# A change to a kernel

A Trainium2 kernel in raw Bass. Each change is traced through the code before it is run; then its result is given, and at the end why.

## The inputs

From the reference program:

~~~python
D_MODEL = 1024
BATCH = 1
SEQ = 256
DEPTH = 2
DEC_BATCH = 1
DEC_SEQ = 64
PAST_LEN = 512
CHUNK = 64
N_MLSTM_LAYERS = (DEPTH + 1) // 2
N_POOL_LAYERS = DEPTH // 2
MLSTM_HEADS = 4
MLSTM_HEAD_DIM = D_MODEL // MLSTM_HEADS
POOL_WINDOWS = (2, 4, 8, 16)
POOL_GROUP = D_MODEL // len(POOL_WINDOWS)
POOL_STATE = max(POOL_WINDOWS) - 1
N_MEM = 256
XATTN_HEADS = 4
XATTN_HEAD_DIM = D_MODEL // XATTN_HEADS
PEER_HEADS = 8
PEER_N_KEYS = 128
PEER_EXPERTS = PEER_N_KEYS * PEER_N_KEYS
PEER_QUERY_DIM = 256
PEER_HALF = PEER_QUERY_DIM // 2
PEER_TOPK = 16
PEER_BLOCK = 256
EPS = 1e-6
kernel_name = "streaming_mlstm_pool_peer_step"
F32 = jnp.float32
_drawn_inputs = setup_inputs
def setup_inputs(seed: int = 0) -> dict:
    key = jax.random.key(seed)
    ks = iter(jax.random.split(key, 40))
    D, H, dh = D_MODEL, MLSTM_HEADS, MLSTM_HEAD_DIM
    def nrm(shape, scale=1.0):
        return jax.random.normal(next(ks), shape, F32) * scale
    def gain(shape):
        return 1.0 + 0.02 * jax.random.normal(next(ks), shape, F32)
    return {
        "x_prompt": nrm((BATCH, SEQ, D)),
        "x_sample": nrm((DEC_BATCH, DEC_SEQ, D)),
        "state_mlstm_C": nrm((N_MLSTM_LAYERS, DEC_BATCH, H, dh, dh), 0.1),
        "state_mlstm_n": nrm((N_MLSTM_LAYERS, DEC_BATCH, H, dh), 0.1),
        "state_mlstm_m": nrm((N_MLSTM_LAYERS, DEC_BATCH, H)),
        "state_pool": nrm((N_POOL_LAYERS, DEC_BATCH, POOL_STATE, D)),
        "cache_mem_k": nrm((DEPTH, DEC_BATCH, N_MEM, XATTN_HEADS, XATTN_HEAD_DIM)),
        "cache_mem_v": nrm((DEPTH, DEC_BATCH, N_MEM, XATTN_HEADS, XATTN_HEAD_DIM)),
        "mem_prompt": nrm((BATCH, N_MEM, D)),
        "g_mix": gain((DEPTH, D)),
        "w_mlstm_in": nrm((N_MLSTM_LAYERS, D, 4 * D + 2 * H), D ** -0.5),
        "b_mlstm_i": nrm((N_MLSTM_LAYERS, H), 0.1),
        "b_mlstm_f": jnp.linspace(3.0, 6.0, H, dtype=F32)[None, :] + nrm((N_MLSTM_LAYERS, H), 0.1),
        "g_mlstm_head": gain((N_MLSTM_LAYERS, D)),
        "w_mlstm_out": nrm((N_MLSTM_LAYERS, D, D), D ** -0.5),
        "w_pool": nrm((N_POOL_LAYERS, len(POOL_WINDOWS), POOL_GROUP, POOL_GROUP), POOL_GROUP ** -0.5),
        "s_pool": gain((N_POOL_LAYERS, D)),
        "g_xattn": gain((DEPTH, D)),
        "g_mem": gain((DEPTH, D)),
        "w_xq": nrm((DEPTH, D, D), D ** -0.5),
        "w_xk": nrm((DEPTH, D, D), D ** -0.5),
        "w_xv": nrm((DEPTH, D, D), D ** -0.5),
        "w_xo": nrm((DEPTH, D, D), D ** -0.5),
        "g_ffn": gain((DEPTH, D)),
        "w_peer_q": nrm((DEPTH, D, PEER_HEADS * PEER_QUERY_DIM), D ** -0.5),
        "peer_keys": nrm((DEPTH, PEER_HEADS, 2, PEER_N_KEYS, PEER_HALF), PEER_HALF ** -0.5),
        "peer_u": nrm((DEPTH, PEER_EXPERTS, D), D ** -0.5),
        "peer_v": nrm((DEPTH, PEER_EXPERTS, D), PEER_HEADS ** -0.5),
        "g_final": gain((D,)),
    }
def setup_inputs(seed=0):
    import zlib
    import numpy as np
    out = dict(_drawn_inputs(seed))
    spreads = {}
    factors = {'s_pool': 2.821, 'g_xattn': 3.929, 'g_mem': 2.836, 'g_final': 2.733}
    for name, (base, spread) in spreads.items():
        noise = np.random.default_rng([zlib.crc32(name.encode()), seed]).standard_normal(out[name].shape)
        drawn = base * np.exp(spread * noise) if base else spread * noise
        out[name] = __import__('jax').numpy.asarray(drawn.astype(out[name].dtype))
    for name, factor in factors.items():
        out[name] = (out[name] * factor).astype(out[name].dtype)
    return out
~~~

## The kernel

This version passes the check below. Parts that the changes do not touch are left out, as marked.

~~~python
from contextlib import ExitStack
import numpy as np
import concourse.bass as bass
import concourse.mybir as mybir
F32, F32R, BF16, U32 = mybir.dt.float32, mybir.dt.float32r, mybir.dt.bfloat16, mybir.dt.uint32
ALU, ACT, AX = mybir.AluOpType, mybir.ActivationFunctionType, mybir.AxisListType
P = 128
D = 1024
KD = D // P
TOK = 320
TILES = ((0, 128), (128, 128), (256, 64))
NP_ = 256
NS = 64
H = 4
DH = D // H
VA = DH + 1
MEM = 256
PH = 8
HP = 2 * PH
NK = 128
TOPK = 16
SLOTS = PH * TOPK
NB = NK
LAG = 56
GB = 20
XU = 4
AHEAD = LAG - GB - XU
UV = (NB - LAG) // 8
GC = 16
NGC = TOK // GC
EPS = 1e-6
NEG = -1e30
POOLW = (2, 4, 8, 16)
POOLST = 15
STAGES = [
# ... lines 36 to 48 left out
DJ, AJ = {}, {}
# ... lines 50 to 54 left out
G_JOBS, U_JOB = (0, 1, 2, 4), 3
GB_UBANKS = (2, 3)
DBANKS = (2, 3, 4, 5)
ABANKS = (0, 1, 6, 7)
WEIGHTS = [("qk", 4), ("vo", 4), ("out", 2), ("memk0", 2), ("memv0", 2), ("xq0", 2), ("xo0", 2), ("pq0", 4),
           ("U0", 64), ("memk1", 2), ("memv1", 2), ("xq1", 2), ("xo1", 2), ("pq1", 4), ("U1", 64)]
WC = {}
# ... lines 62 to 65 left out
def job_after(name, local):
    if name == "qk" or name[:2] == "xq":
        return "d", DJ[name] + 4 * (local + 1)
    if name == "vo":
        return ("d", DJ["v"] + 3 * (local + 1)) if local < 2 else ("a", AJ["o"] + 3 * (local - 1))
    if name[:3] == "mem":
        return "d", DJ[name] + 2 * (local + 1)
    if name[:2] == "pq":
        return "a", AJ[name] + 4 * (local + 1)
    return "d", DJ[name] + 3 * (local + 1)
def by_feature(name):
    return name == "qk" or name[1] == "q"
SPLIT = {}
_lo = _used = 0
_prev = None
for _n, _k in WEIGHTS:
    if _n[0] == "U":
        SPLIT[_n, 0] = _lo, _used, _prev
        _lo, _used, _prev = _lo + 4 * NB, _used + 3 * NB, ("a", AJ["uv" + _n[1]] + NB - LAG)
        continue
    for _i in range(_k):
        SPLIT[_n, _i] = _lo, _used, _prev
        _lo, _used, _prev = _lo + 16, _used + (12 if by_feature(_n) else 15), job_after(_n, _i)
def split_base(l, block):
    return SPLIT[f"pq{l}", 0][0] + 4 * block
def used_base(l, block):
    return SPLIT[f"pq{l}", 0][1] + 3 * block
GAINS = ("mix0", "head", "mem0", "xn0", "fn0", "mix1", "spool", "mem1", "xn1", "fn1", "final")
NORMS = ("mix0", "xn0", "fn0", "mix1", "xn1", "fn1", "final")
def tri():
    return np.where(np.tril(np.ones((P, P), bool)), np.float32(0), np.float32(NEG)).astype(np.float32)
# ... lines 97 to 122 left out
    def __init__(self, eng, sem):
        self.eng, self.sem, self.n, self.i, self.per, self.base = eng, sem, 0, None, 0, 0
    def __call__(self, ins):
        self.n += 1
        ins.then_inc(self.sem, 1)
        self.eng.wait_ge(self.sem, self.n if self.i is None else self.i * self.per + self.n)
    def after(self, back):
        if self.n > back:
            self.eng.wait_ge(self.sem, self.n - back)
    def mark(self, ins):
        self.n += 1
        ins.then_inc(self.sem, 1)
    def restart(self):
        self.after(0)
        self.eng.sem_clear(self.sem)
        self.n = 0
    def loop(self, i, per):
        self.i, self.per, self.base = i, per, self.n
    def done(self, iterations):
        assert self.n - self.base == self.per, (self.n - self.base, self.per)
        self.n, self.i = self.base + iterations * self.per, None
def build(nc, t_in, t_out):
    with ExitStack() as ctx:
        def sb(name, cols, dt=F32):
            return ctx.enter_context(nc.sbuf_tensor(name, [P, cols], dt))
        def sem(name):
            return ctx.enter_context(nc.semaphore(name))
        g_dram = [nc.dram_tensor(f"gates_{l}", (NGC, P, NK // 8, 8 * GC), F32, kind="Internal").ap() for l in range(2)]
# ... lines 151 to 161 left out
        psum = ctx.enter_context(nc.psum_tensor("psum", [P, 8, 512], F32))
        def view(t, off, *dims):
            n = int(np.prod(dims))
            a = t[:, off:off + n]
            if len(dims) == 2:
                return a.rearrange("p (a b) -> p a b", b=dims[1])
            if len(dims) == 3:
                return a.rearrange("p (a b c) -> p a b c", b=dims[1], c=dims[2])
            if len(dims) == 4:
                return a.rearrange("p (a b c d) -> p a b c d", b=dims[1], c=dims[2], d=dims[3])
            return a
# ... lines 173 to 177 left out
        W = [view(w_ring, s * KD * 512, KD, 512) for s in range(2)]
# ... lines 179 to 266 left out
        top_ready, exp_ready, picked_ready, oh_ready = (
            sem(n) for n in ("top_ready", "exp_ready", "picked_ready", "oh_ready"))
        w_hi_ready, w_lo_ready, quarter_used = (sem(n) for n in ("w_hi_ready", "w_lo_ready", "quarter_used"))
        vhi_ready, v_split, p_split, v_summed, acc_emptied, acc_copied = (
            sem(n) for n in ("vhi_ready", "v_split", "p_split", "v_summed", "acc_emptied", "acc_copied"))
# ... lines 272 to 274 left out
        def at(i, per, n):
            return n if i is None else i * per + n
        filled_sem = {"d": d_filled, "a": a_filled}
        def chunk_quarter(name, local, i, q, part):
            raw = W[(WC[name] + local) % 2]
            if by_feature(name):
                return raw[:, 2 * q:2 * q + 2, bass.ds(i * P, P)], wq[:, q, part]
            return raw[:, i * 2 + q // 2, (q % 2) * 2 * P:(q % 2 + 1) * 2 * P], wq_row[:, q, part]
        def lower_group(eng, name, local, i):
            for q in range(4):
                raw, dst = chunk_quarter(name, local, i, q, 1)
                eng.wait_ge(w_hi_ready, i * 4 + (SPLIT[name, local][0] + q + 1))
                eng.tensor_tensor(dst, raw, chunk_quarter(name, local, i, q, 0)[1].bitcast(F32), ALU.subtract
                                  ).then_inc(w_lo_ready, 1)
        def quarter(block, m, q):
            return block[:, 2 * q:2 * q + 2, m * P:(m + 1) * P] if block.shape[-1] == 512 else block[:, m, 2 * q:2 * q + 2, :]
        def x_ready(norm, t):
            if norm == "mix0":
                return x_loaded[t], 16
            if norm in ("xn0", "xn1"):
                return (d_emptied, DJ["out"] + 4 + t) if norm == "xn0" else (pooled, 9 + t + 1)
            if norm in ("fn0", "fn1"):
                return d_emptied, DJ["xo" + norm[2]] + 4 + t
            l = 0 if norm == "mix1" else 1
            return (acc_emptied, 4 * l + 2 * t + 2) if t < 2 else (d_emptied, DJ[f"fold{l}"] + 2)
        @block.sync
        def _(sp):
            for k, (off, rows) in enumerate(TILES):
                src = t_in["x_prompt"][0, off:off + rows] if k < 2 else t_in["x_sample"][0]
                sp.dma_start(x[0:rows, k, :], src).then_inc(x_loaded[k], 16)
            flat = [(n, k) for n, cnt in WEIGHTS for k in range(cnt)]
            def chunk(stage, local, src):
                c = WC[stage] + local
                if c >= 2:
                    name, k = flat[c - 2]
                    sp.wait_ge(w_lo_ready, SPLIT[name, 0][0] + (16 * (k + 1) if name[0] != "U" else 8 * (k + 1)))
                    if name[0] == "U":
                        sp.wait_ge(v_split, NB * (int(name[1]) + 1))
                sp.dma_start(W[c % 2], src).then_inc(w_loaded[c % 2], 16)
            def stage(name, src):
                for k in range(src.shape[0]):
                    chunk(name, k, src[k])
            stage("qk", t_in["w_qk"])
            stage("vo", t_in["w_vo"])
            stage("out", t_in["w_out"])
            for l in range(2):
                if l == 0:
                    sp.wait_ge(state_stored, 64)
                else:
                    sp.wait_ge(p_split, NB)
                    sp.dma_start(wpool, t_in["w_pool"]).then_inc(pool_loaded, 16)
                    sp.dma_start(arena[:, 2048:4352], t_in["bands"]).then_inc(pool_loaded, 16)
                    sp.wait_ge(prefix_clear, 1)
                    sp.dma_start(u[NS:NS + POOLST, 2, :], t_in["state_pool"]).then_inc(prefix_loaded, 16)
                sp.dma_start(memx, t_in["mem_prompt"].rearrange("(b p) d -> p b d", p=P)).then_inc(mem_loaded, 16)
                chunk(f"memk{l}", 0, t_in["w_xk"][l][0])
                sp.dma_start(skT, t_in["cache_kT"][l].rearrange("(b p) m -> p b m", p=P)).then_inc(cache_loaded, 16)
                sp.dma_start(sv_, t_in["cache_v"][l].rearrange("(b p) d -> p b d", p=P)).then_inc(cache_loaded, 16)
                chunk(f"memk{l}", 1, t_in["w_xk"][l][1])
                stage(f"memv{l}", t_in["w_xv"][l])
                stage(f"xq{l}", t_in["w_xq"][l])
                stage(f"xo{l}", t_in["w_xo"][l])
                stage(f"pq{l}", t_in["w_pq"][l])
                U, V = t_in["peer_u"][l], t_in["peer_v"][l]
                for k in range(2):
                    sp.wait_ge(w_lo_ready, split_base(l, 4 * (3 + k)))
                    sp.dma_start(Ublk[k], U[k]).then_inc(w_loaded[k], 16)
                ubase = split_base(l, HP)
                with sp.Fori(0, (LAG - XU) // 4) as i:
                    for s in range(2):
                        sp.wait_ge(w_lo_ready, i * 16 + (ubase + 8 * (s + 1)))
                        sp.dma_start(Ublk[s], U[i * 2 + (2 + s)]).then_inc(w_loaded[s], 16)
                def u_load(i, q):
                    sp.wait_ge(w_lo_ready, i * 32 + (ubase + 4 * LAG + 8 * (q + 1)))
                    sp.dma_start(Ublk[q % 2], U[i * 4 + (LAG // 2 + 2 + q)]).then_inc(w_loaded[q % 2], 16)
                def v_load(i, q):
                    sp.wait_ge(v_split, i * 8 + (NB * l + 2 * q + 2))
                    sp.dma_start(v_raw[q % 2], V[i * 4 + (2 + q)]).then_inc(v_loaded[q % 2], 16)
                def g_load(i):
                    sp.wait_ge(p_split, i * 8 + NB * l)
                    sp.wait_ge(g_loaded, i * 16 + 16 * (16 * l + 1))
                    sp.dma_start(g_ring[:, (i + 1) % 2], g_dram[l][:, :, i + 1].rearrange("c j x -> j c x")
                                 ).then_inc(g_loaded, 16)
                def round_loads(i, u_chunks):
                    for q in range(4):
                        if q < u_chunks:
                            u_load(i, q)
                        v_load(i, q)
                sp.wait_ge(g_stored[0], 16 * (NGC // 2) * (l + 1))
                sp.dma_start(v_raw[0], V[0]).then_inc(v_loaded[0], 16)
                sp.wait_ge(g_stored[1], 16 * (NGC // 2) * (l + 1))
                sp.dma_start(g_ring[:, 0], g_dram[l][:, :, 0].rearrange("c j x -> j c x")).then_inc(g_loaded, 16)
                sp.dma_start(v_raw[1], V[1]).then_inc(v_loaded[1], 16)
                for s in range(2):
                    sp.wait_ge(w_lo_ready, ubase + 4 * (LAG - XU) + 8 * (s + 1))
                    sp.dma_start(Ublk[s], U[LAG // 2 + s]).then_inc(w_loaded[s], 16)
                sp.wait_ge(g_loaded, 16 * (16 * l + 1))
                sp.dma_start(g_ring[:, 1], g_dram[l][:, :, 1].rearrange("c j x -> j c x")).then_inc(g_loaded, 16)
                round_loads(0, 4)
                with sp.Fori(1, UV - 1) as i:
                    g_load(i)
                    round_loads(i, 4)
                g_load(UV - 1)
                round_loads(UV - 1, 2)
                with sp.Fori(UV, 15) as i:
                    g_load(i)
                    round_loads(i, 0)
                for q in range(2):
                    v_load(15, q)
        @block.gpsimd
        def _(pool):
            pool.dma_start(ident, t_in["constants"][:, 0:P]).then_inc(ident_loaded, 16)
            def gain_load(k):
                if k >= 2:
                    sm, v = {"mix0": (u_ready, 3), "head": (y_ready, 12), "mem0": (mu_ready, 2), "xn0": (u_ready, 6),
                             "fn0": (u_ready, 9), "mix1": (u_ready, 12), "spool": (pooled, 12),
                             "mem1": (mu_ready, 4), "xn1": (u_ready, 15)}[GAINS[k - 2]]
                    pool.wait_ge(sm, v)
                pool.dma_start(gain[:, k % 2], t_in["gains"][k].partition_broadcast(P)).then_inc(gain_loaded[k % 2], 16)
            gain_load(0)
            pool.dma_start(wg, t_in["w_gates"]).then_inc(mix_loaded, 16)
            pool.dma_start(b4[0:4, :], t_in["b_gates"]).then_inc(mix_loaded, 16)
            pool.wait_ge(init_done, 1)
            pool.dma_start(cst[:, P:], t_in["constants"][:, P:]).then_inc(tables_loaded, 16)
            pool.dma_start(m0c[:, 2, :], t_in["state_m"].partition_broadcast(P)).then_inc(mix_loaded, 16)
            pool.dma_start(C_aug, t_in["state_Cn"].rearrange("(b p) e -> p b e", p=P)).then_inc(mix_loaded, 16)
            gain_load(1)
            def lower_chunk(name, local, first=0):
                with pool.Fori(first, 4) as i:
                    lower_group(pool, name, local, i)
            for name in ("qk", "vo"):
                for c in range(4):
                    lower_chunk(name, c)
            gain_load(2)
            lower_group(pool, "out", 0, 0)
            pool.wait_ge(d_emptied, DJ["state"] + 16)
            for buf, out in ((C_new, "Cn_p"), (C_aug, "Cn_s")):
                pool.dma_start(t_out[out].rearrange("(b p) e -> p b e", p=P), buf).then_inc(state_stored, 16)
            pool.dma_start(t_out["m_p"], selev[0:1, H:2 * H]).then_inc(state_stored, 16)
            pool.dma_start(t_out["m_s"], selev[0:1, 3 * H:4 * H]).then_inc(state_stored, 16)
            lower_chunk("out", 0, 1)
            gain_load(3)
            lower_chunk("out", 1)
            for l in range(2):
                if l == 0:
                    gain_load(4)
                else:
                    pool.wait_ge(u_ready, 12)
                    pool.dma_start(t_out["pool_p"], u[P - POOLST:P, 1, :]).then_inc(pool_stored, 16)
                    pool.dma_start(t_out["pool_s"], u[NS - POOLST:NS, 2, :]).then_inc(pool_stored, 16)
                    gain_load(7)
                    gain_load(8)
                    gain_load(9)
                pool.wait_ge(d_emptied, DJ[f"memk{l}"] + 4)
                pool.dma_start(t_out["mem_k"][l].rearrange("(b p) d -> p b d", p=P), mk).then_inc(mem_stored, 16)
                pool.wait_ge(d_emptied, DJ[f"memv{l}"] + 4)
                pool.dma_start(t_out["mem_v"][l].rearrange("(b p) d -> p b d", p=P), mv_).then_inc(mem_stored, 16)
                for c in range(2):
                    lower_chunk(f"xq{l}", c)
                pool.wait_ge(d_filled, DJ[f"sc{l}"] + 12)
                pool.dma_start(keysT, t_in["peer_keys"][l]).then_inc(keys_loaded, 16)
                for c in range(2):
                    lower_chunk(f"xo{l}", c)
                if l == 0:
                    gain_load(5)
                    gain_load(6)
                else:
                    gain_load(10)
                def lower_parts(i, per, block, raw, m):
                    for q in range(4):
                        pool.wait_ge(w_hi_ready, at(i, 4 * per, split_base(l, block) + q + 1))
                        pool.tensor_tensor(wq[:, q, 1], quarter(raw, m, q), wq[:, q, 0].bitcast(F32), ALU.subtract
                                           ).then_inc(w_lo_ready, 1)
                with pool.Fori(0, 2) as i:
                    for m in range(8):
                        lower_parts(i, 8, m, W[(WC[f"pq{l}"] + m // 4) % 2], m % 4)
                with pool.Fori(0, AHEAD // 4) as i:
                    for r in range(4):
                        lower_parts(i, 4, HP + r, Ublk[r // 2], r % 2)
                def store_gates(i, r):
                    pool.wait_ge(a_emptied, i * 20 + (AJ[f"gb{l}"] + 5 * r + 5))
                    pool.dma_start(g_dram[l][i * 4 + r], g_stage[r % 2].rearrange("p (a b) t -> p a (b t)", b=8)
                                   ).then_inc(g_stored[r % 2], 16)
                for r in range(4):
                    lower_parts(None, 0, HP + AHEAD + r, Ublk[r // 2], r % 2)
                    if r:
                        store_gates(0, r - 1)
                with pool.Fori(1, 5) as i:
                    for r in range(4):
                        lower_parts(i, 4, HP + AHEAD + r, Ublk[r // 2], r % 2)
                        store_gates(i if r else i - 1, (r - 1) % 4)
                store_gates(4, 3)
                with pool.Fori(0, (NB - LAG + XU) // 4) as i:
                    for r in range(4):
                        lower_parts(i, 4, HP + LAG - XU + r, Ublk[r // 2], r % 2)
            for t, (off, rows) in enumerate(TILES):
                pool.wait_ge(u_ready, 18 + t + 1)
                dst = t_out["y_p"][off:off + rows] if t < 2 else t_out["y_s"]
                pool.dma_start(dst, u[0:rows, t, :]).then_inc(y_stored, 16)
            pool.wait_ge(y_stored, 48)
            pool.wait_ge(mem_stored, 64)
            pool.wait_ge(pool_stored, 32)
            pool.wait_ge(state_stored, 64)
        @block.tensor
        def _(pe):
            def d_bank(n, i=None, per=0):
                if i is None:
                    if n >= 4:
                        pe.wait_ge(d_emptied, n - 3)
                else:
                    assert per % 4 == 0 and n >= 4
                    pe.wait_ge(d_emptied, i * per + (n - 3))
                return psum[:, DBANKS[n % 4], :]
            def a_bank(n, i=None, per=0):
                if i is None:
                    if n >= 4:
                        pe.wait_ge(a_emptied, n - 3)
                else:
                    assert per % 4 == 0 and n >= 4
                    pe.wait_ge(a_emptied, i * per + (n - 3))
                return psum[:, ABANKS[n % 4], :]
            def transposes(stage, src, tiles, n_ready, ready, first=0):
                n = DJ[stage]
                for t, (off, rows) in enumerate(tiles):
                    pe.wait_ge(ready, n_ready + t + 1)
                    for q in range(2):
                        bank = d_bank(n)
                        for b in range(4):
                            last = pe.transpose(bank[:, b * P:b * P + rows], src(t, rows, 4 * q + b), ident[0:rows, 0:rows])
                        last.then_inc(d_filled, 1)
                        n += 1
            def u_transposes(stage, norm):
                transposes(stage, lambda t, rows, b: u[0:rows, t, b * P:(b + 1) * P], TILES, 3 * norm, u_ready)
            def split_block(i, per, base, bank, filled=a_filled, quarters=range(4)):
                for q in quarters:
                    pe.wait_ge(w_lo_ready, at(i, 4 * per, base + q + 1))
                    for kk in range(2):
                        k = 2 * q + kk
                        hi, lo = wq[:, q, 0, kk, :], wq[:, q, 1, kk, :]
                        pe.matmul(bank[:, 0:TOK], hi, uT_hi[:, k, :], start=k == 0, stop=False)
                        pe.matmul(bank[:, 0:TOK], hi, uT_lo[:, k, :], start=False, stop=False)
                        last = pe.matmul(bank[:, 0:TOK], lo, uT_hi[:, k, :], start=False, stop=k == KD - 1)
                    last.then_inc(quarter_used if q < 3 else filled, 1)
            def feature_major(name, n_chunks):
                def pair(i):
                    for m in range(8):
                        split_block(i, 8, SPLIT[name, 0][0] + 4 * m, d_bank(DJ[name] + m, i, 8), d_filled)
                if n_chunks == 2:
                    pair(None)
                else:
                    with pe.Fori(0, n_chunks // 2) as i:
                        pair(i)
            def token_major(stage, name, local, tiles, bank_of=d_bank, filled=d_filled, jobs=DJ, base=0):
                banks = [None] * len(tiles)
                for r in range(16):
                    k, n = r // 2, r % 2
                    pe.wait_ge(w_lo_ready, SPLIT[name, local][0] + r + 1)
                    w_hi, w_lo = wq_row[:, r % 4, 0], wq_row[:, r % 4, 1]
                    for t, (off, rows) in enumerate(tiles):
                        if r == 0:
                            banks[t] = bank_of(jobs[stage] + base + t)
                        out = banks[t][0:rows, n * 2 * P:(n + 1) * 2 * P]
                        hi, lo = uT_hi[:, k, off:off + rows], uT_lo[:, k, off:off + rows]
                        for a, (lhs, rhs) in enumerate(((hi, w_hi), (hi, w_lo), (lo, w_hi))):
                            last = pe.matmul(out, lhs, rhs, start=r == 0 and a == 0, stop=k == KD - 1 and a == 2,
                                             skip_group_check=True)
                        if r == 15:
                            last.then_inc(filled, 1)
                    if r < 15:
                        last.then_inc(quarter_used, 1)
            pe.wait_ge(ident_loaded, 16)
            u_transposes("mixn0", 0)
            pe.wait_ge(d_emptied, DJ["mixn0"] + 6)
            feature_major("qk", 4)
            pe.wait_ge(u32_ready, 1)
            pe.wait_ge(mix_loaded, 64)
            for g in range(2):
                bank = d_bank(DJ["gates"] + g)
                for k in range(KD):
# ... lines 554 to 590 left out
            def mix_job(h, k):
                return DJ["mix"] + (5 * h + (0 if k == 0 else k + (1 if h < H - 1 else 0)) if k == 0 or h < H - 1
                                    else 5 * h + k)
            def mix_order():
                n = DJ["mix"]
                for h in range(H + 1):
                    if h < H:
                        yield n, h, 0
                        n += 1
                    if h >= 1:
                        for k in range(1, 5):
                            yield n, h - 1, k
                            n += 1
# ... lines 604 to 648 left out
            def memory(l):
                mt = ((0, P), (P, P))
                transposes(f"memT{l}", lambda t, rows, b: u[0:rows, t, b * P:(b + 1) * P], mt, 2 * l, mu_ready)
                pe.wait_ge(d_emptied, DJ[f"memT{l}"] + 4)
                for c in range(2):
                    token_major(f"memk{l}", f"memk{l}", c, mt, base=2 * c)
                for c in range(2):
                    token_major(f"memv{l}", f"memv{l}", c, mt, base=2 * c)
                pe.wait_ge(d_emptied, DJ[f"memk{l}"] + 4)
                for j in range(4):
                    bank = d_bank(DJ[f"memkT{l}"] + j)
                    for b in range(2):
                        for t in range(2):
                            last = pe.transpose(bank[:, b * MEM + t * P:b * MEM + (t + 1) * P],
                                                mk[:, t, (2 * j + b) * P:(2 * j + b + 1) * P], ident)
                    last.then_inc(d_filled, 1)
# ... lines 665 to 797 left out
        def _(act):
            step = Chain(act, act_step)
            def norm_stats(norm, index, extra=()):
                for sm, v in extra:
                    act.wait_ge(sm, v)
                for t, (off, rows) in enumerate(TILES):
                    sm, v = x_ready(norm, t)
                    act.wait_ge(sm, v)
                    step(act.activation(u[0:rows, t, :], x[0:rows, t, :], ACT.Square, accum_out=ss[0:rows, t:t + 1]))
                    act.activation(std[0:rows, t:t + 1], ss[0:rows, t:t + 1], ACT.Sqrt, bias=eps_c[0:rows, :], scale=1.0 / D
                                   ).then_inc(std_ready, 1)
# ... lines 809 to 819 left out
            def upper_chunk(name, local, part):
                base, used, prev = SPLIT[name, local]
                def group(i):
                    for q in range(4):
# ... lines 824 to 843 left out
            def upper(name, *local):
                for c in local:
                    upper_chunk(name, c, 0)
                    upper_chunk(name, c, 1)
            def output_gate(c):
                for t, (off, rows) in enumerate(TILES):
                    n = AJ["o"] + 3 * c + t
                    act.wait_ge(a_filled, n + 1)
                    act.activation(u[0:rows, t, c * 512:(c + 1) * 512], psum[0:rows, ABANKS[n % 4], :], ACT.Sigmoid
                                   ).then_inc(a_emptied, 1)
# ... lines 854 to 864 left out
            def log_weights(h):
                for t, (off, rows) in enumerate(TILES):
                    a, z = ((0, 128), (128, 384), (384, 448))[t]
                    act.activation(wts[0:rows, h, a:z], wts[0:rows, h, a:z], ACT.Exp, bias=negm[0:rows, t, h:h + 1]
                                   ).then_inc(w_ready, 1)
# ... lines 870 to 901 left out
            def memory(l):
                upper(f"memk{l}", 0, 1)
                norm_stats(f"xn{l}", 1 + 3 * l, extra=((d_filled, DJ[f"memT{l}"] + 4),))
                upper(f"memv{l}", 0, 1)
            def peer(l):
                def upper_parts(i, per, block, raw, m, load, prev_job, prev_filled=a_filled, quarters=range(4)):
                    if load is not None and 0 in quarters:
                        c = load[1]
                        act.wait_ge(w_loaded[c % 2], at(i, load[0], 16 * (c // 2 + 1)))
                    for q in quarters:
                        if q < 3:
                            act.wait_ge(quarter_used, at(i, 3 * per, used_base(l, block) - 2 + q))
                        else:
                            act.wait_ge(prev_filled, at(i, prev_job[0], prev_job[1] + 1))
                        act.activation(wq[:, q, 0], quarter(raw, m, q), ACT.Copy).then_inc(w_hi_ready, 1)
                def upper_pq(m, prev):
                    c = WC[f"pq{l}"] + m // 4
                    upper_parts(None, 0, m, W[c % 2], m % 4, (0, c) if m % 4 == 0 else None, (0, prev),
                                d_filled if m == 0 else a_filled)
                def upper_u(i, per, r, at_block, prev, prev_per, quarters=range(4)):
                    b = at_block + r
                    upper_parts(i, per, HP + b, Ublk[(b // 2) % 2], b % 2,
                                (4 * per, WC[f"U{l}"] + b // 2) if b % 2 == 0 else None, (prev_per, prev),
                                quarters=quarters)
# ... lines 926 to 968 left out
                def vhi(i, r):
                    if r % 2 == 0:
                        act.wait_ge(v_loaded[(r // 2) % 2], i * 32 + 16 * (32 * l + r // 4 + 1))
                    act.wait_ge(v_summed, i * 8 + ((NB + 2) * l + r + 1))
                    act.activation(vhl[:, r % 2, 0, :], v_raw[(r // 2) % 2][:, r % 2, :], ACT.Copy).then_inc(vhi_ready, 1)
                def uv_round(i, last=False):
                    for r in range(8):
                        n = AJ[f"uv{l}"] + r
                        vhi(i, r)
                        if not (last and r == 7):
                            upper_u(i, 8, r + 1, LAG, n, 8)
                        act.wait_ge(a_filled, i * 8 + (n + 1))
                        act.wait_ge(p_split, i * 8 + (NB * l + r + 1))
                        act.activation(act8[:, i % (LAG // 8), r, :], psum[:, r % 2, 0:TOK], ACT.Gelu).then_inc(a_emptied, 1)
# ... lines 983 to 1001 left out
        def _(dve):
            step = Chain(dve, dve_step)
            row_step = Chain(dve, dve_row_step)
            def full(n, i=None, per=0):
                dve.wait_ge(d_filled, n + 1 if i is None else i * per + (n + 1))
                return psum[:, DBANKS[n % 4], :]
            def scale_rows(norm, index, gidx):
                dve.wait_ge(gain_loaded[gidx % 2], 16 * (gidx // 2 + 1))
                for t, (off, rows) in enumerate(TILES):
                    dve.wait_ge(std_ready, 3 * index + t + 1)
                    step(dve.reciprocal(rstd[0:rows, t:t + 1], std[0:rows, t:t + 1]))
                    dve.scalar_tensor_tensor(out=u[0:rows, t, :], in0=x[0:rows, t, :], scalar=rstd[0:rows, t:t + 1],
                                             in1=gain[0:rows, gidx % 2, :], op0=ALU.mult, op1=ALU.mult).then_inc(u_ready, 1)
            def empty_transposes(stage, tiles):
                jobs = [(off, rows, q) for off, rows in tiles for q in range(2)]
                def operands(k):
                    off, rows, q = jobs[k]
                    bank = psum[:, DBANKS[(DJ[stage] + k) % 4], :].rearrange("p (b c) -> p b c", c=P)[:, :, 0:rows]
                    return bank, uT_hi[:, 4 * q:4 * q + 4, off:off + rows], uT_lo[:, 4 * q:4 * q + 4, off:off + rows]
                for k in range(len(jobs) + 1):
                    if k < len(jobs):
                        full(DJ[stage] + k)
                        bank, hi, _ = operands(k)
                        step.mark(dve.tensor_copy(hi, bank))
                    if k:
                        step.after(1 if k < len(jobs) else 0)
                        bank, hi, lo = operands(k - 1)
                        dve.tensor_tensor(lo, bank, hi.bitcast(F32), ALU.subtract).then_inc(d_emptied, 1)
            def add_to_x(stage, halves=(0, 1)):
                for c in halves:
                    for t, (off, rows) in enumerate(TILES):
                        dst = x[0:rows, t, c * 512:(c + 1) * 512]
                        dve.tensor_tensor(dst, full(DJ[stage] + 3 * c + t)[0:rows, :], dst, ALU.add).then_inc(d_emptied, 1)
# ... lines 1035 to 1066 left out
                    bank = full(DJ["v"] + 3 * c + t)
                    dve.tensor_copy(v_aug[0:rows, t, 2 * c:2 * c + 2, 0:DH], bank[0:rows, :].rearrange("p (h e) -> p h e", e=DH)
                                    ).then_inc(d_emptied, 1)
            dve.wait_ge(tables_loaded, 16)
            bank = full(DJ["cols"])
            step(dve.tensor_copy(br[:, 0:2, :], bank[:, 0:16].rearrange("p (t c) -> p t c", c=8)))
            dve.tensor_copy(br[0:NS, 2, :], bank[0:NS, 16:24]).then_inc(d_emptied, 1)
            dve.wait_ge(d_emptied, DJ["cols"] + 1)
            for h in range(H):
                bank = full(DJ["rb"] + h)
                b0, b1, b2 = br[:, 0, h:h + 1], br[:, 1, h:h + 1], br[0:NS, 2, h:h + 1]
                dve.scalar_tensor_tensor(out=wts[:, h, 0:128], in0=bank[:, 0:128], scalar=b0, in1=tri_m, op0=ALU.add, op1=ALU.add)
                dve.tensor_scalar(wts[:, h, 128:256], bank[:, 0:128], b1, None, ALU.add)
                dve.scalar_tensor_tensor(out=wts[:, h, 256:384], in0=bank[:, 128:256], scalar=b1, in1=tri_m, op0=ALU.add, op1=ALU.add)
                dve.scalar_tensor_tensor(out=wts[0:NS, h, 384:448], in0=bank[0:NS, NP_:TOK], scalar=b2, in1=tri_m[0:NS, 0:NS],
                                         op0=ALU.add, op1=ALU.add).then_inc(d_emptied, 1)
            dve.wait_ge(d_emptied, DJ["rb"] + H)
            for h in range(H):
                for t, (off, rows) in enumerate(TILES):
                    a, z = ((0, 128), (128, 384), (384, 448))[t]
                    ins = dve.tensor_reduce(rmax[0:rows, t, h:h + 1], wts[0:rows, h, a:z], AX.X, ALU.max)
            step(ins)
            step(dve.tensor_tensor(inter, br[:, :, 0:H], m0c, ALU.add))
            step(dve.tensor_copy(bm[:, :, 0:H], br[:, :, 0:H]))
            step(dve.tensor_tensor(bm[:, :, H:2 * H], rmax, inter, ALU.max))
            step(dve.tensor_tensor(idiff, inter, bm[:, :, H:2 * H], ALU.subtract))
            dve.tensor_scalar(negm, bm[:, :, H:2 * H], -1.0, None, ALU.mult).then_inc(m_ready, 1)
            dve.wait_ge(gain_loaded[1], 16)
            for c in range(2):
                dve.wait_ge(a_emptied, AJ["o"] + 3 * (c + 1))
                for t, (off, rows) in enumerate(TILES):
                    dst = u[0:rows, t, c * 512:(c + 1) * 512]
                    ins = dve.tensor_tensor(dst, dst, gain[0:rows, 1, c * 512:(c + 1) * 512], ALU.mult)
            step(ins)
            bank = full(DJ["sel"])
            dve.tensor_copy(selev, bank[:, 0:16]).then_inc(d_emptied, 1)
            dve.wait_ge(d_emptied, DJ["sel"] + 1)
            se = selev.rearrange("p (g a h) -> p g a h", g=2, a=2)
            step(dve.tensor_tensor(blm, se[:, :, 0, :], se[:, :, 1, :], ALU.subtract))
            step(dve.tensor_tensor(wsarg[:, 0:2, :], br[:, 0:2, H:2 * H], blm[:, 0:1, :].to_broadcast([P, 2, H]), ALU.add))
            step(dve.tensor_tensor(wsarg[:, 2, :], br[:, 2, H:2 * H], blm[:, 1, :], ALU.add))
            dve.tensor_tensor(garg, blm[:, 1, :], m0c[:, 2, :], ALU.add).then_inc(ws_arg, 1)
            for h in range(H):
                for t, (off, rows) in enumerate(TILES):
                    a, z = ((0, 128), (128, 384), (384, 448))[t]
                    bank = full(DJ["qkt"] + 3 * h + t)
                    dve.wait_ge(w_ready, 3 * h + t + 1)
                    dve.scalar_tensor_tensor(out=wts[0:rows, h, a:z], in0=bank[0:rows, 0:z - a], scalar=DH ** -0.5,
                                             in1=wts[0:rows, h, a:z], op0=ALU.mult, op1=ALU.mult).then_inc(d_emptied, 1)
            n = DJ["ktok"]
            dve.wait_ge(ws_ready, 2)
            for t, (off, rows) in enumerate(TILES):
                for q in range(2):
                    bank = full(n)
                    for hh in range(2):
                        h = 2 * q + hh
                        ins = dve.tensor_scalar(kw[0:rows, t, h * DH:(h + 1) * DH], bank[0:rows, hh * DH:(hh + 1) * DH],
                                                wscol[0:rows, t, h:h + 1], DH ** -0.5, ALU.mult, ALU.mult)
                    ins.then_inc(d_emptied, 1)
                    n += 1
            def head_stats(h):
                for t, (off, rows) in enumerate(TILES):
                    step.mark(dve.bn_stats(bnst[0:rows, 4 * t + h, :], hn[0:rows, t, h, 0:DH]))
            dve.wait_ge(mexp_ready, 2)
            n = DJ["mix"]
            for hh in range(H + 1):
                if hh < H:
                    bank = full(n)
                    dve.tensor_copy(swT[:, hh % 2, 0:384], bank[:, 0:384])
                    dve.tensor_copy(swT[0:NS, hh % 2, 384:448], bank[0:NS, 384:448]).then_inc(d_emptied, 1)
                    n += 1
                if hh >= 1:
                    h = hh - 1
                    for t in range(2):
                        dve.tensor_copy(hn[:, t, h, :], full(n)[:, 0:VA]).then_inc(d_emptied, 1)
                        n += 1
                    dve.tensor_scalar(qc_tmp[0:NS, h % 2, :], full(n)[0:NS, 0:VA], ainter[0:NS, 2, h:h + 1], None, ALU.mult
                                      ).then_inc(d_emptied, 1)
                    n += 1
                    dve.wait_ge(d_emptied, n)
                    dve.tensor_tensor(hn[0:NS, 2, h, :], full(n)[0:NS, 0:VA], qc_tmp[0:NS, h % 2, :], ALU.add).then_inc(d_emptied, 1)
                    n += 1
                    if h:
                        head_stats(h - 1)
            dve.wait_ge(d_emptied, n)
            head_stats(H - 1)
            step(dve.scalar_tensor_tensor(out=rinv, in0=hn[:, :, :, DH], scalar=-1.0, in1=hn[:, :, :, DH], op0=ALU.mult, op1=ALU.max))
            step(dve.tensor_tensor(rinv, rinv, emneg, ALU.max))
            step(dve.reciprocal(rinv, rinv))
            for t, (off, rows) in enumerate(TILES):
                for h in range(H):
                    ins = dve.bn_aggr(mv[0:rows, t, h, :], bnst[0:rows, 4 * t + h, :])
            step(ins)
            step(dve.tensor_tensor(sdev, mv[:, :, :, 1], rinv, ALU.mult))
            dve.tensor_tensor(sdev, sdev, rinv, ALU.mult).then_inc(var_ready, 1)
            dve.wait_ge(sdev_ready, 1)
            step(dve.reciprocal(srec, sdev))
            step(dve.tensor_tensor(srec, srec, rinv, ALU.mult))
            dve.scalar_tensor_tensor(out=nmean, in0=mv[:, :, :, 0], scalar=-1.0, in1=srec, op0=ALU.mult, op1=ALU.mult
                                     ).then_inc(norm_ready, 1)
            for t, (off, rows) in enumerate(TILES):
                for h in range(H):
                    y = hn[0:rows, t, h, 0:DH]
                    dve.wait_ge(z_ready, 4 * t + h + 1)
                    dve.tensor_tensor(y, y, u[0:rows, t, h * DH:(h + 1) * DH], ALU.mult).then_inc(y_ready, 1)
            def memory_rows(l):
                gidx = 2 if l == 0 else 7
                dve.wait_ge(gain_loaded[gidx % 2], 16 * (gidx // 2 + 1))
                for t in range(2):
                    dve.wait_ge(mstd_ready, 2 * l + t + 1)
                    step(dve.reciprocal(mrstd[:, t:t + 1], mstd[:, t:t + 1]))
                    dve.scalar_tensor_tensor(out=u[:, t, :], in0=memx[:, t, :], scalar=mrstd[:, t:t + 1], in1=gain[:, gidx % 2, :],
                                             op0=ALU.mult, op1=ALU.mult).then_inc(mu_ready, 1)
            empty_transposes("yT", TILES)
            for b in range(KD):
                dve.tensor_copy(C_new[:, b, :], full(DJ["state"] + b)[:, 0:VA]).then_inc(d_emptied, 1)
            for b in range(KD):
                dve.scalar_tensor_tensor(out=C_aug[:, b, :], in0=C_aug[:, b, :], scalar=gstate[:, b // 2:b // 2 + 1],
                                         in1=full(DJ["state"] + KD + b)[:, 0:VA], op0=ALU.mult, op1=ALU.add
                                         ).then_inc(d_emptied, 1)
            add_to_x("out", (0,))
            memory_rows(0)
            add_to_x("out", (1,))
            def memory(l):
                order = [(f"memk{l}", 0, mk), (f"memk{l}", 1, mk), (f"memv{l}", 0, mv_), (f"memv{l}", 1, mv_)]
                lower_group(dve, f"memk{l}", 0, 0)
                empty_transposes(f"memT{l}", ((0, P), (P, P)))
                for k, (name, c, dst) in enumerate(order):
                    with dve.Fori(1, 4) as i:
                        lower_group(dve, name, c, i)
                    if k < 3:
                        lower_group(dve, order[k + 1][0], order[k + 1][1], 0)
                    else:
                        scale_rows(f"xn{l}", 1 + 3 * l, 3 if l == 0 else 8)
                    for t in range(2):
                        dve.tensor_copy(dst[:, t, c * 512:(c + 1) * 512], full(DJ[name] + 2 * c + t)).then_inc(d_emptied, 1)
                for j in range(4):
                    dve.tensor_copy(mkT[:, 2 * j:2 * j + 2, :], full(DJ[f"memkT{l}"] + j).rearrange("p (b m) -> p b m", m=MEM)
                                    ).then_inc(d_emptied, 1)
            def attend(l, norm):
                empty_transposes(f"xn{l}", TILES)
                for m in range(8):
                    dve.tensor_copy(qT[:, m, :], full(DJ[f"xq{l}"] + m)[:, 0:TOK]).then_inc(d_emptied, 1)
                def normalise(j):
                    rows = TILES[j % 3][1]
                    dve.wait_ge(d_emptied, DJ[f"sc{l}"] + j + 1)
                    step(dve.reciprocal(rinv_p[0:rows, j:j + 1], rsum[0:rows, j:j + 1]))
                    dve.tensor_scalar(probs[0:rows, j, :], probs[0:rows, j, :], rinv_p[0:rows, j:j + 1], None, ALU.mult
                                      ).then_inc(p_ready, 1)
                for j in range(3 * H):
                    rows = TILES[j % 3][1]
                    n = DJ[f"sc{l}"] + j
                    step(dve.tensor_reduce(nmx[0:rows, j:j + 1], full(n)[0:rows, 0:MEM], AX.X, ALU.max))
                    dve.tensor_scalar(nmx[0:rows, j:j + 1], nmx[0:rows, j:j + 1], -DH ** -0.5, None, ALU.mult).then_inc(mx_ready, 1)
                    if j >= 2:
                        normalise(j - 2)
                normalise(3 * H - 2)
                normalise(3 * H - 1)
                for n, h, k in av_order(l):
                    if k < 2:
                        dve.tensor_copy(probsT[:, h % 2, k, :], full(n)[:, 0:TOK]).then_inc(d_emptied, 1)
                    else:
                        b, bank = 2 * h + k - 2, full(n)[:, 0:TOK]
                        step(dve.tensor_copy(uT_hi[:, b, :], bank))
                        dve.tensor_tensor(uT_lo[:, b, :], bank, uT_hi[:, b, :].bitcast(F32), ALU.subtract).then_inc(d_emptied, 1)
                add_to_x(f"xo{l}")
            def best16(r, values):
                def each(op):
                    for t, (off, rows) in enumerate(TILES):
                        row_step.after(2)
                        row_step.mark(op(t, rows))
                each(lambda t, rows: dve.max(v16[0:rows, r, t, 0:8], values[0:rows, t, :]))
                each(lambda t, rows: dve.max_index(i16[0:rows, r, t, 0:8], v16[0:rows, r, t, 0:8], values[0:rows, t, :]))
                n = values.shape[-1]
                each(lambda t, rows: dve.match_replace(spare[0:rows, t, 0:n], v16[0:rows, r, t, 0:8], values[0:rows, t, :],
                                                       -3.0e38))
                each(lambda t, rows: dve.max(v16[0:rows, r, t, 8:16], spare[0:rows, t, 0:n]))
                each(lambda t, rows: dve.max_index(i16[0:rows, r, t, 8:16], v16[0:rows, r, t, 8:16], spare[0:rows, t, 0:n]))
            def choose(l):
                with dve.Fori(0, HP // 4) as i:
                    for r in range(4):
                        row_step.after(15)
                        bank = full(DJ[f"pq{l}"] + r, i, 4)[:, 0:3 * P].rearrange("p (t n) -> p t n", n=P)
                        row_step.mark(dve.tensor_copy(cur[:, r % 2, 0:2, :], bank[:, 0:2, :]))
                        row_step.mark(dve.tensor_copy(cur[0:NS, r % 2, 2, :], bank[0:NS, 2, :]))
                        row_step.after(0)
                        dve.sem_inc(d_emptied, 1)
                        best16(r, cur[:, r % 2])
                    row_step.after(0)
                    row_step.mark(dve.tensor_copy(sval[:, bass.ds(i * 4, 4)], v16))
                    row_step.mark(dve.tensor_copy(sidx[:, bass.ds(i * 4, 4)], i16))
                    row_step.restart()
                sv2 = sval.rearrange("p (h a) t k -> p h a t k", a=2)
                si2 = sidx16.rearrange("p (h a) t k -> p h a t k", a=2)
                with dve.Fori(0, PH) as i:
                    for t, (off, rows) in enumerate(TILES):
                        row_step.mark(dve.tensor_tensor(cand[0:rows, t, :].rearrange("p (a b) -> p a b", b=TOPK),
                                                        sv2[0:rows, i, 0, t, :].unsqueeze(2).to_broadcast([rows, TOPK, TOPK]),
                                                        sv2[0:rows, i, 1, t, :].unsqueeze(1).to_broadcast([rows, TOPK, TOPK]),
                                                        ALU.add))
                    best16(0, cand)
                    row_step.after(0)
                    row_step.mark(dve.tensor_copy(top[:, i], v16[:, 0]))
                    row_step.mark(dve.tensor_copy(tpos.bitcast(U32)[:, i], i16[:, 0]))
                    row_step.restart()
                for t, (off, rows) in enumerate(TILES):
                    gate = picked[0:rows, t, 2, :].rearrange("p (h k) -> p h k", k=TOPK)
                    dve.tensor_tensor(gate, top[0:rows, :, t, :], top[0:rows, :, t, 0:1].to_broadcast([rows, PH, TOPK]),
                                      ALU.subtract).then_inc(top_ready, 1)
                for t in range(3):
                    bits = cand.bitcast(U32)[:, t, :].rearrange("p (a h k) -> p a h k", a=2, k=TOPK)
                    tp = tpos.bitcast(U32)[:, :, t, :]
                    dve.tensor_scalar(bits[:, 0], tp, 4, None, ALU.logical_shift_right)
                    ins = dve.tensor_scalar(bits[:, 1], tp, 15, None, ALU.bitwise_and)
                step(ins)
                dve.tensor_copy(iota16, iota[:, 0:TOPK])
                dve.tensor_copy(sidx16, sidx)
                step(dve.tensor_copy(pij, cand.bitcast(U32).rearrange("p t (a h k) -> p t a h k", a=2, k=TOPK)))
                for t, (off, rows) in enumerate(TILES):
                    shape = [rows, 4, TOPK, TOPK]
                    for a in range(2):
                        for q in range(2):
                            hs = slice(4 * q, 4 * q + 4)
                            ins = dve.tensor_tensor(eq[0:rows, q], pij[0:rows, t, a, hs, :].unsqueeze(3).to_broadcast(shape),
                                                    iota16[0:rows].unsqueeze(1).unsqueeze(1).to_broadcast(shape),
                                                    ALU.is_equal)
                        step(ins)
                        for q in range(2):
                            hs = slice(4 * q, 4 * q + 4)
                            ins = dve.tensor_tensor(eq[0:rows, q], eq[0:rows, q],
                                                    si2[0:rows, hs, a, t, :].unsqueeze(2).to_broadcast(shape), ALU.mult)
                        step(ins)
                        for q in range(2):
                            hs = slice(4 * q, 4 * q + 4)
                            out = picked[0:rows, t, a, :].rearrange("p (h k) -> p h k", k=TOPK)[:, hs, :]
                            ins = dve.tensor_reduce(out, eq[0:rows, q], AX.X, ALU.add)
                        step(ins)
            def peer(l, norm):
                scale_rows(f"fn{l}", norm, 4 if l == 0 else 9)
                empty_transposes(f"fn{l}", TILES)
                step(dve.memset(v16, 0.0))
                step(dve.memset(i16.bitcast(F32), 0.0))
                choose(l)
                for t, (off, rows) in enumerate(TILES):
                    dve.wait_ge(exp_ready, 3 * l + t + 1)
                    gate = picked[0:rows, t, 2, :].rearrange("p (h k) -> p h k", k=TOPK)
                    step(dve.tensor_reduce(sume[0:rows, t, 0:PH], gate, AX.X, ALU.add))
                    step(dve.reciprocal(sume[0:rows, t, PH:2 * PH], sume[0:rows, t, 0:PH]))
                    dve.tensor_tensor(gate, gate, sume[0:rows, t, PH:2 * PH].unsqueeze(2).to_broadcast([rows, PH, TOPK]), ALU.mult
                                      ).then_inc(picked_ready, 1)
                for t, (off, rows) in enumerate(TILES):
                    bank = full(DJ[f"slot{l}"] + t)[:, 0:3 * P].rearrange("p (a c) -> p a c", c=P)
                    dve.tensor_copy(slots[:, :, off:off + rows], bank[:, :, 0:rows]).then_inc(d_emptied, 1)
# ... lines 1320 to 1391 left out
def av_order(l):
    n = DJ[f"av{l}"]
    for h in range(H + 1):
        for k in ((0, 1) if h < H else ()):
            yield n, h, k
            n += 1
        for k in ((2, 3) if h >= 1 else ()):
            yield n, h - 1, k
            n += 1
def av_pt_done(l, h):
    return max(n for n, hh, k in av_order(l) if hh == h and k < 2) + 1
PQ_ORDER = [("q", 0)] + [x for m in range(7) for x in (("q", m + 1), ("s", m))] + [("s", 7)]
OUTPUTS = {"y_p": (NP_, D), "y_s": (NS, D), "Cn_p": (D, VA), "m_p": (1, H), "pool_p": (POOLST, D),
           "mem_k": (2, MEM, D), "mem_v": (2, MEM, D), "Cn_s": (D, VA), "m_s": (1, H), "pool_s": (POOLST, D)}
def chunks(w):
    return np.ascontiguousarray(w.reshape(KD, P, -1, 512).transpose(2, 1, 0, 3))
# ... lines 1408 to 1432 left out
def results(r):
    def state(cn, m):
        return (cn[:, 0:DH].reshape(1, 1, H, DH, DH), cn[:, DH].reshape(1, 1, H, DH), m.reshape(1, 1, H))
    return (r["y_p"].reshape(1, NP_, D), r["y_s"].reshape(1, NS, D), *state(r["Cn_p"], r["m_p"]),
            r["pool_p"].reshape(1, 1, POOLST, D), r["mem_k"].reshape(2, 1, MEM, H, DH), r["mem_v"].reshape(2, 1, MEM, H, DH),
            *state(r["Cn_s"], r["m_s"]), r["pool_s"].reshape(1, 1, POOLST, D))
def kernel(**inputs):
    import concourse.bacc as bacc
    from concourse.bass_utils import run_bass_kernel_spmd
    nc = bacc.Bacc("TRN2", target_bir_lowering=False, num_devices=1)
    arrays = layout(inputs)
    t_in = {k: nc.dram_tensor(k, v.shape, F32, kind="ExternalInput").ap() for k, v in arrays.items()}
    t_out = {k: nc.dram_tensor(k, shape, F32, kind="ExternalOutput").ap() for k, shape in OUTPUTS.items()}
    build(nc, t_in, t_out)
    r = run_bass_kernel_spmd(nc, [arrays], core_ids=[0])
    return results(r.results[0])
~~~

## The check

Each version is built for the chip and then run in the instruction-level simulator with its race detector on. The run must end, and the outputs must be finite and agree with the reference within bounds. A version can fail by a data race, a semaphore race, a deadlock, NaN or inf, wrong values, a read of memory that it has not written, or a refusal by the build. The simulator fills memory that was never written with NaN and refuses most reads of bytes that still belong to an earlier tile.

## Change 1, to the kernel above

~~~diff
--- before.py
+++ after.py
@@ -425,6 +425,7 @@
                     gain_load(7)
                     gain_load(8)
                     gain_load(9)
+                lower_group(pool, f"memk{l}", 0, 0)
                 pool.wait_ge(d_emptied, DJ[f"memk{l}"] + 4)
                 pool.dma_start(t_out["mem_k"][l].rearrange("(b p) d -> p b d", p=P), mk).then_inc(mem_stored, 16)
                 pool.wait_ge(d_emptied, DJ[f"memv{l}"] + 4)
@@ -1189,7 +1190,6 @@
             add_to_x("out", (1,))
             def memory(l):
                 order = [(f"memk{l}", 0, mk), (f"memk{l}", 1, mk), (f"memv{l}", 0, mv_), (f"memv{l}", 1, mv_)]
-                lower_group(dve, f"memk{l}", 0, 0)
                 empty_transposes(f"memT{l}", ((0, P), (P, P)))
                 for k, (name, c, dst) in enumerate(order):
                     with dve.Fori(1, 4) as i:
~~~

### Trace

1. Hunks.
 - Hunk 1 (Pool): `lower_group(pool, f"memk{l}", 0, 0)` is added after the gain loads and before `pool.wait_ge(d_emptied, DJ[f"memk{l}"] + 4)`, for both l. It touches `W[...]`, `wq_row[:, 0..3, 0]` (read), `wq_row[:, 0..3, 1]` (written), `w_hi_ready` (wait) and `w_lo_ready` (four increments).
 - Hunk 2 (DVE): the same call on `dve`, first in `memory(l)` before `empty_transposes(f"memT{l}", ...)`, is removed. The loop `with dve.Fori(1, 4) as i: lower_group(dve, name, c, i)` stays on DVE.

2. Operand legality. Pool already runs this helper for "vo" and "out", with the same SBUF shapes (two inputs of 256 columns) and the same ALU subtract. No PSUM is touched. This place closes.

3. Can Pool deadlock before reaching the new call at l=0? It passes `gain_load(4)`, which waits `(mu_ready, 2)`. `memory_rows(0)` gives both increments, on DVE, before `memory(0)`. They do not need memk0, so Pool arrives.

4. The same question at l=1. Pool waits `u_ready` 12, `pooled` 12 and `mu_ready` 4. `memT1` transposes on PE wait `mu_ready`, and DVE empties them in `memory(1)`, so `memory_rows(1)` comes earlier on DVE. `scale_rows("xn1", ...)` inside `memory(1)` needs std from ACT, which waits `pooled` up to 12, and no printed line of `memory` increments `pooled`. The DVE call site is left out, but nothing printed makes those counts depend on a lowered memk1 quarter. No cycle is shown.

5. Entry handoff: can group 0 be counted ahead of the preceding chunk's lowering? "out" chunk 1 and U0 are lowered by Pool, so the new increments follow them on the same engine. Before the change, `add_to_x("out", (1,))` waited for the finished out jobs before DVE lowered. Either arrangement orders the entry.

6. Exit handoff, Pool group 0 to DVE group 1. Let B = `SPLIT["memk0", 0][0]`. Pool waits `w_hi_ready` B+1..B+4 and gives `w_lo_ready` B+1..B+4. DVE at i=1 waits `i * 4 + (B + q + 1)`, that is B+5..B+8, and gives four more increments on the same semaphore. Does B+5 on `w_hi_ready` imply that all four Pool subtractions are complete?

7. What B+5 implies. ACT has written the high part of r=4, which reuses slot `r % 4` = 0. The body of `upper_chunk` is left out. The printed counterpart `upper_parts` frees each of the slots q < 3 with the one `quarter_used` count for that slot, and the 15 used counts per chunk fit one per r < 15. On that scheme r=4 needs PE to have finished r=0.

8. PE for r=0 does `pe.wait_ge(w_lo_ready, SPLIT[name, local][0] + r + 1)`, so B+1, which is Pool's q=0 only. After r=0 PE increments `quarter_used` and waits B+2 for r=1. Thus DVE's r=4 increment is ordered after Pool's q=0, but not after Pool's q=1, 2 or 3.

9. Could other DVE waits close it? The lines before the loop are now only `empty_transposes("memT0", ...)`, waiting `d_filled` for four transpose jobs. PE issues those before `token_major`, so they say nothing of q=1..3. Formerly DVE did group 0 itself, in its own queue before group 1, and one engine gave every memk and memv increment. That order is gone.

10. Concrete schedule. Pool has finished q=0 (`w_lo_ready` = B+1) and is delayed on q=1. PE uses r=0, ACT refills slot 0, `w_hi_ready` reaches B+5, and DVE subtracts r=4 and makes `w_lo_ready` B+2. PE's wait for r=1 is then met by DVE's increment, and `wq_row[:, 1, 1]` is read before Pool writes it. The Trainium skill's overview says the engines run in parallel and synchronise only through semaphores, so nothing else closes this.

11. Other trips. i=2 and i=3 are DVE only. Once PE has passed r=3 with the right values, the mixing ends. Chunk 1 and both memv chunks have group 0 on DVE still. The later return to Pool for `xq` follows `pool.wait_ge(d_emptied, DJ[f"memv{l}"] + 4)`, which needs all memv lowerings. At l=1 the same exit gap recurs.

12. Weighing. Pool normally reaches q=1 early, so values may come out right in one timing. The count B+2 can nevertheless be met by either of two unordered increments, independently of that timing. An unordered read of the low quarter by PE is its consequence and ranks second. Deadlock and a build refusal were not found. The forecast is a semaphore race on `w_lo_ready` in memk0's first chunk, subject to the left-out `upper_chunk` lines.

Verdict before the run: it fails with a semaphore race (chance of passing: 8 in 100).

### Result

The version failed with a semaphore race.

~~~text
SemaphoreRace: DVE (I-14686) increments semaphore 155:w_lo_ready from 164 to 165 and is not ordered after PE (I-4239)'s wait for it >= 162, which can be met by Pool (I-1272) (incremented it to 162) and also by this update: on hardware the wait may pass after either.
~~~

## Trying a fix

Steps 6 to 10 found this. With B = 160 for memk0, PE's wait for 162 is r=1, Pool's 162 is q=1, and DVE's 164 to 165 opens group 1. A repair must order DVE's first increment after Pool's fourth.

~~~diff
--- before.py
+++ after.py
@@ -1192,4 +1192,5 @@
                 order = [(f"memk{l}", 0, mk), (f"memk{l}", 1, mk), (f"memv{l}", 0, mv_), (f"memv{l}", 1, mv_)]
                 empty_transposes(f"memT{l}", ((0, P), (P, P)))
+                dve.wait_ge(w_lo_ready, SPLIT[f"memk{l}", 0][0] + 4)
                 for k, (name, c, dst) in enumerate(order):
                     with dve.Fori(1, 4) as i:
~~~

DVE now waits for B+4 before group 1, in both layers, so its increments follow every increment that PE's waits for B+1 to B+4 count. The memT banks are emptied before this wait, so PE can proceed. Pool's group 0 needs only ACT's high parts and counts given before memory(l). The remaining risk is a cycle at l=1 through the left-out pooling lines, which looks small. Chance of passing: 91 in 100.

The patched version passed the check.

The pass confirms that the added wait ends the reported race and closes no cycle in the simulator, the left-out pooling lines at l=1 included; the patched version was not run on a chip. It cures the fault and leaves group 0 on Pool. Ordering DVE's first increment after PE's waits for B+1 to B+4 would also satisfy the counting rule. It gives up the overlap of DVE's group 1 with the rest of Pool's group 0, which was the unsafe part. The printed code shows no other place to mend: the handoff back to Pool already waits for the memv jobs.

## Why change 1 failed

The deciding rule is that of counting waits: an increment that a wait did not count, but that could also meet it, is safe only when it is ordered after the wait or after the increments that the wait counted. DVE's first increment was ordered after neither. Before the change DVE made both groups' increments in one queue, and that protected PE's waits.

A chip could be harmed: engines synchronise only through semaphores, by the Trainium skill's overview, so with Pool late PE could read `wq_row[:, 1, 1]` before Pool writes it (not run).

The trace in hindsight. The forecast before the run was right, and steps 8 and 10 decided it. Step 7 rested on the left-out `upper_chunk`, inferred from `upper_parts` and the 15 used counts per chunk. The message bears it out only as far as DVE's update is not ordered after PE's wait. The early read of the low quarter, ranked second in step 12, has the same cause, and the patched version closes it by the same wait. That version's pass also settles the deadlock doubt left open in step 4 for the simulator. The recurrence at l=1 in step 11 was not shown by a run, since the reported counts are those of the first layer; the repair sits inside `memory(l)` and covers both.

To carry over. When part of a series of increments on one counting semaphore moves to another engine, check at each handoff that the second engine's first increment is ordered after the first engine's last increment, or after the waits that count the first engine's increments. An event that implies only the first of those increments is not enough.
